# Two-layer transformer trunk: differential and stick-breaking attention, mixture of experts

A Trainium2 kernel in Tile, and a series of changes to it. Each change is traced through the code, then its result is given.

The kernel runs two layers over 512 tokens of width 1024: differential attention in layer 0, stick-breaking attention in layer 1, each followed by 32 experts with 64 places each and a loop for overflowing tokens. Weights stream from HBM through the 16 pieces of `slots`, handed out by `alloc`, `fetch` and `release`; `split_weights` turns each projection piece into a high and a low part in `rslots` for the matmuls. Adaptive-norm projections are computed in pieces between the attention steps (`ada_later`) and go to the DRAM tiles `mods`, from which shifts, scales and gates are read back. `Line` interleaves projection units with attention, keeping two weight pieces open. Data dependencies are ordered in the order of the code, and `behind` adds edges for priority.

## The inputs

The reference program's inputs, by name, type and shape:

~~~text
x: float32 [1, 512, 1024]
c: float32 [1, 1024]
norm1_g: float32 [2, 1024]
norm2_g: float32 [2, 1024]
ada_w: float32 [2, 1024, 6144]
ada_b: float32 [2, 6144]
diff_w_in: float32 [1, 1024, 3072]
diff_w_out: float32 [1, 1024, 1024]
diff_lambda_q1: float32 [1, 64]
diff_lambda_k1: float32 [1, 64]
diff_lambda_q2: float32 [1, 64]
diff_lambda_k2: float32 [1, 64]
diff_subln_g: float32 [1, 128]
sb_w_in: float32 [1, 1024, 3072]
sb_w_out: float32 [1, 1024, 1024]
router_group_w: float32 [2, 1024, 4]
router_group_b: float32 [2, 4]
router_expert_w: float32 [2, 1024, 32]
router_expert_b: float32 [2, 4, 8]
expert_w_gate: float32 [2, 32, 1024, 512]
expert_w_up: float32 [2, 32, 1024, 512]
expert_w_down: float32 [2, 32, 512, 1024]
final_norm_g: float32 [1024]
~~~

## The kernel

This version passes the check below. Parts that the changes do not touch are left out, as marked.

~~~python
from collections import deque
from contextlib import ExitStack
import concourse.bass as bass
import concourse.tile as tile
from concourse import mybir
from concourse.masks import make_identity
from concourse._compat import with_exitstack
F32 = mybir.dt.float32
F32R = mybir.dt.float32r
I32 = mybir.dt.int32
AF = mybir.ActivationFunctionType
ALU = mybir.AluOpType
AX = mybir.AxisListType
PSUM = bass.MemoryType.PSUM
DRAM = bass.MemoryType.DRAM
P = 128
S = 512
NT = S // P
D = 1024
KB = D // P
NE = 32
F = 512
CAP = 64
NXB = 15
BIG = 1e30
NF = 16
NR = 8
def _bc(ap, shape):
    return ap.broadcast_to(shape)
@with_exitstack
def trunk_kernel(ctx: ExitStack, tc: tile.TileContext, io):
    nc = tc.nc
    pe, act, dve, pool = nc.tensor, nc.scalar, nc.vector, nc.gpsimd
    const = ctx.enter_context(tc.tile_pool(name="const", bufs=1))
    big = ctx.enter_context(tc.tile_pool(name="big", bufs=1))
    small = ctx.enter_context(tc.tile_pool(name="small", bufs=2))
    ps = ctx.enter_context(tc.tile_pool(name="ps", bufs=1, space=PSUM))
    dram = ctx.enter_context(tc.tile_pool(name="dram", bufs=1, space=DRAM))
    class Ring:
        def __init__(self, aps):
            self.aps, self.k = aps, -1
        def __call__(self):
            self.k += 1
            return self.aps[self.k % len(self.aps)]
    banks = ps.tile([P, 8, 512], F32, name="banks")
# ... lines 46 to 49 left out
    slots = big.tile([P, NF, 2048], F32, name="slots")
    rslots = big.tile([P, NR, 2048], F32R, name="rslots")
# ... lines 52 to 55 left out
    state = {"reserve": 0}
    def alloc(n=1):
        assert len(free) >= n, (len(free), n)
        return [free.popleft() for _ in range(n)]
# ... lines 60 to 67 left out
    def release(ss):
        free.extend(ss)
        pump()
    def reserve(n):
        state["reserve"] = n
        pump()
    def fetch():
        while True:
            if not loaded:
                while not free and not loaded and (later or ada_ends):
                    ada_later()
                if not loaded:
                    emit(free.popleft())
            s, ada = loaded.popleft()
            if ada is None:
                return s
            later.append((s, ada))
    def ada_later(most=1, end=None):
        if ada_ends and (end is None or len(ada_ends) == end):
            ada_ends.popleft()()
        for _ in range(min(most, len(later))):
            if len(ada_ends) > 1:
                break
            s, ada = later.popleft()
            ada_step(s, *ada)
    def sl(s):
        return slots[:, s, :]
    def parts_of(tile_, ss, width):
        return [tile_[:, s, width * k:width * k + width] for s in ss for k in range(2048 // width)]
    R_HI, R_LO, R_W = (0, 1), (2, 3), (4, 5, 6, 7)
    R_ROWS, R_RING = 4, (5, 6, 7)
    def rs_(s):
        return rslots[:, s, :]
    def queue_load(src, shape=None, ada=None, pieces=1):
        def go(dst):
            w = 2048 // pieces
# ... lines 104 to 122 left out
    def ex_views(l):
        g = io["expert_w_gate"][l].rearrange("e (p kb) f -> e p (kb f)", p=P)
        u = io["expert_w_up"][l].rearrange("e (p kb) f -> e p (kb f)", p=P)
        d = io["expert_w_down"][l].rearrange("e (p fb) c -> e p (fb c)", p=P)
        return g, u, d
    def q_experts(l):
        for pr in range(NE // 2):
            for v in ex_views(l):
                for hf in range(2):
                    for e in (2 * pr, 2 * pr + 1):
                        queue_load(v[e][:, 2048 * hf:2048 * (hf + 1)], pieces=2 if pr in (0, 1, NE // 2 - 1) else 1)
    ADA_AFTER = ((0, 2, 3, 3, 2, 2, 2, 2, 2, 2, 2, 2),
                 (0, 0, 0, 3, 3, 3, 3, 4, 0, 0, 0, 0))
    WIN = [io["diff_w_in"][0], io["sb_w_in"][0]]
    WOUT = [io["diff_w_out"][0], io["sb_w_out"][0]]
    for kb in range(KB):
        q_ada(0, 0, kb)
    for l in range(2):
        thirds = ((0, 1), (0, 2), (1, 0)) if l == 0 else ((1, 1), (1, 2))
        chunks = deque((ll, t, kb) for ll, t in thirds for kb in range(KB))
        for g in range(4):
            for n, part in enumerate(part_order(l, g)):
                q_win(WIN[l], g, part)
                for _ in range(min(ADA_AFTER[l][3 * g + n], len(chunks))):
                    q_ada(*chunks.popleft())
        for j in range(4):
# ... lines 149 to 152 left out
    def behind(inst, *others):
        for other in others:
            tc.add_manual_dep(inst.ins, other.ins.name, no_sync, reason="lesser work comes later")
    x_sl = alloc(2)
    x_v = io["x"].rearrange("o (t p) d -> p (o t) d", p=P)
    consts = const.tile([P, 732], F32, name="consts")
# ... lines 159 to 165 left out
    pump()
    def xt(ss, i):
        return slots[:, ss[i // 2], 1024 * (i % 2):1024 * (i % 2) + 1024]
    ident = consts[:, 0:128]
    make_identity(nc, ident)
    ones_r = const.tile([P, P], F32R, name="ones_r")
# ... lines 172 to 182 left out
    negd = const.tile([P, S], F32, name="negd")
# ... lines 184 to 204 left out
    grow = const.tile([32, P], F32, name="grow")
# ... lines 206 to 211 left out
    def router_loads(l, *order):
        w = const.tile([P, KB, 40], F32, name="wr")
# ... lines 214 to 218 left out
        b = const.tile([1, 40], F32, name="rb")
# ... lines 220 to 223 left out
    def late_loads():
# ... lines 225 to 231 left out
        lsum = small.tile([P, 2], F32, name="lsum")
# ... lines 233 to 242 left out
    mods = [dram.tile([3, 2048], F32, name=f"mods{l}") for l in range(2)]
    def ada_prepare(l, t, *order):
        bias = const.tile([P, 512], F32, name="adab")
# ... lines 246 to 284 left out
    def ada_end(l, t):
# ... lines 286 to 288 left out
        if (l, t) in ((1, 0), (1, 2)):
            release([acc_sl.pop()])
    def ada_flush(last, keep=0):
        while True:
            if keep and pending[0][1] is None:
# ... lines 294 to 300 left out
    def ada_columns(l, t, link=lambda inst: inst):
# ... lines 302 to 305 left out
        cols = const.tile([P, 4, 4], F32, name=f"cols{t}", bufs=2 if t == 0 else 1)
# ... lines 307 to 312 left out
    def ada_half(l, t, half):
        return mods[l][t, 1024 * half:1024 * half + 1024]
    def ada_columns_perm(l, t, half, name):
        at = 676 + 16 * l + 8 * (t // 2)
        cols = consts[:, at:at + KB]
        nc.scalar.dma_start(cols, ada_half(l, t, half).rearrange("(p kb) -> p kb", kb=KB))
        if t == 2:
            g = consts[:, 716 + 8 * l:724 + 8 * l]
            nc.scalar.dma_start(g, io["norm2_g"][l].rearrange("(p kb) -> p kb", kb=KB))
            dve.scalar_tensor_tensor(cols, cols, 1.0, g, op0=ALU.add, op1=ALU.mult)
        return cols
    def ada_rows(l, t, half, dst):
        nc.scalar.dma_start(dst, _bc(ada_half(l, t, half).rearrange("(o c) -> o c", o=1), [P, D]))
    def row_sumsq(x_ap, junk, out):
        act.activation(junk, x_ap, AF.Square, accum_out=out)
    def rstd_of(ssq, n, eps, cnt):
        r = small.tile([P, n], F32, name="rstd")
# ... lines 330 to 333 left out
    def newton(r, ssq, eps, n, cnt):
        t = small.tile([P, n], F32, name=f"nwt{n}")
# ... lines 336 to 339 left out
    def norm_transposed(xs, dst, ring4):
        ssq = small.tile([P, NT], F32, name="ssq")
# ... lines 342 to 371 left out
    def norm_modulate_tile(i, xs, cols, ring4, ring2):
        ssq = small.tile([P, 1], F32, name="ssqt")
# ... lines 374 to 395 left out
    wk = [0]
    def split_weights(s, hold=None):
        hs, ls = R_W[2 * (wk[0] % 2)], R_W[2 * (wk[0] % 2) + 1]
        wk[0] += 1
        for hf in range(2):
            cs_ = slice(1024 * hf, 1024 * hf + 1024)
            i = act.activation(rs_(hs)[:, cs_], sl(s)[:, cs_], AF.Copy)
            j = dve.tensor_tensor(rs_(ls)[:, cs_], sl(s)[:, cs_], rs_(hs)[:, cs_].bitcast(F32), op=ALU.subtract)
            if hold:
                if hold[0]:
                    behind(i, hold[0])
                behind(j, hold[1])
        release([s])
        return hs, ls
    def rT(ss, kb, tok=slice(0, S)):
        return rs_(ss[kb // 4])[:, 512 * (kb % 4) + tok.start:512 * (kb % 4) + tok.stop]
    class Line:
        def __init__(self, units, holds):
            self.units, self.todo, self.holds = deque(), deque(), holds
            self.left, self.w, self.open = {}, {}, 0
            for key, unit in units:
                self.add(key, unit)
        def split(self, n=2):
            while self.todo and self.open < n:
                key = self.todo.popleft()
                self.w[key] = split_weights(fetch(), self.holds.get(key))
                self.open += 1
        def add(self, key, unit):
            if key not in self.left:
                self.left[key] = 0
                self.todo.append(key)
            self.left[key] += 1
            self.units.append((key, unit))
        def run(self, n=1):
            for _ in range(n):
                self.split()
                key, unit = self.units.popleft()
                unit(*self.w[key])
                self.left[key] -= 1
                self.open -= not self.left[key]
    def qkv_views(qkv_sl, g):
        half = slice(1024 * (g % 2), 1024 * (g % 2) + 1024)
        q = sl(qkv_sl[0])[:, half].rearrange("p (c t) -> p c t", c=2)
        k = sl(qkv_sl[1])[:, half].rearrange("p (c t) -> p c t", c=2)
        v = sl(qkv_sl[2])[:, half].rearrange("p (t c) -> p t c", t=NT)
        return q, k, v
    def qkv_units(l, g, qkv_sl, order, link):
        def columns_unit(part, c, hs, ls):
            q, k, _ = qkv_views(qkv_sl, g)
# ... lines 445 to 472 left out
    def oT_block(oT_sl, hb):
        return sl(oT_sl[hb // 4])[:, 512 * (hb % 4):512 * (hb % 4) + 512]
    class Diff:
        def __init__(self, qkv_sl, oT_sl, work):
            self.qkv_sl, self.oT_sl = qkv_sl, oT_sl
            w = [sl(s) for s in work]
            def maps(ap):
                return ap.rearrange("p (m t) -> p m t", m=2)
            self.se = (maps(w[0][:, 0:1792]), maps(w[1][:, 0:768]))
            self.aT = (w[1][:, 768:1664], w[1][:, 1664:2048])
            self.bias = Ring([w[2][:, 512 * n:512 * n + 512] for n in range(2)])
            self.o1 = [w[2][:, 512 * n:512 * n + 512].rearrange("p (t e) -> p t e", t=NT) for n in (2, 3)]
            self.junk = w[3][:, 0:P]
            self.inv, self.now, self.ssq = {}, None, None
        def scores(self, n, lower):
            g, c = divmod(n, 2)
            q, k, _ = qkv_views(self.qkv_sl, g)
            if lower:
                pts = [banks[:, 2:4, :]] * 2
                blocks = ((1, 0, 0), (0, 256, 256))
            else:
                pts = [banks[:, 2:4, :], banks[:, 4:6, :]]
                blocks = ((3, 0, 0), (2, 512, 0))
                self.inv[n] = small.tile([P, 2, 2, 2], F32, name="inv")
                self.now = self.bias()
                act.activation(self.now, negd, AF.Copy, scale=-2.0 ** -(n + 1))
            se, inv, bias = self.se[lower], self.inv[n][:, lower], self.now
            for pt, (qb, at, p0) in zip(pts, blocks):
                kl = P * (qb + 1)
                for m in range(2):
                    ms = slice(64 * m, 64 * m + 64)
                    chain(pe.matmul(pt[:, m, p0:p0 + kl], lhsT=q[ms, c, P * qb:P * qb + P], rhs=k[ms, c, 0:kl],
                                    start=True, stop=True))
            st = small.tile([P, 2, 2, 2], F32, name="st")
            low, tot = st[:, 0], st[:, 1]
            for j, (pt, (qb, at, p0)) in enumerate(zip(pts, blocks)):
                kl = P * (qb + 1)
                for m in range(2):
                    s_ = se[:, m, at:at + kl]
                    dve.tensor_tensor_reduce(s_, pt[:, m, p0:p0 + kl], bias[:, S - kl:S], op0=ALU.add,
                                             op1=ALU.min, scale=1.0, scalar=3e38, accum_out=low[:, j, m:m + 1])
                    act.activation(s_, s_, AF.Exp, scale=-1.0, bias=low[:, j, m:m + 1], accum_out=tot[:, j, m:m + 1])
            dve.reciprocal(inv, tot)
            coef = small.tile([P, 2], F32, name="coef")
            dve.scalar_tensor_tensor(coef, tot[:, :, 0], neglam, inv[:, :, 1], op0=ALU.mult, op1=ALU.mult)
            for j, (qb, at, _) in enumerate(blocks):
                kl = P * (qb + 1)
                dve.scalar_tensor_tensor(se[:, 0, at:at + kl], se[:, 1, at:at + kl], coef[:, j:j + 1],
                                         se[:, 0, at:at + kl], op0=ALU.mult, op1=ALU.add)
# ... lines 522 to 532 left out
        def values(self, n):
            g, c = divmod(n, 2)
            v = qkv_views(self.qkv_sl, g)[2]
            pov = banks[:, 7, :].rearrange("p (t e) -> p t e", t=NT)
            for qb in (3, 2, 1, 0):
                for kb in range(qb + 1):
                    if qb > 1:
                        aT, b = self.aT[0], 2 * kb + qb - 2 if kb < 3 else 6
                    else:
                        aT, b = self.aT[1], qb + kb
                    chain(pe.matmul(pov[:, qb, :], lhsT=aT[:, P * b:P * b + P], rhs=v[:, kb, P * c:P * c + P],
                                    start=(kb == 0), stop=(kb == qb)))
            if c == 0:
                self.ssq = small.tile([P, 8], F32, name="ssq8")
            o1, inv = self.o1[c], self.inv[n]
            for h in range(2):
                ov = o1[:, 2 - 2 * h:4 - 2 * h, :][:, ::-1, :]
                pv = pov[:, 2 - 2 * h:4 - 2 * h, :][:, ::-1, :]
                dve.tensor_tensor(ov, pv, _bc(inv[:, h, :, 0:1], [P, 2, P]), op=ALU.mult)
            for qb in range(NT):
                act.activation(self.junk, o1[:, qb, :], AF.Square, accum_out=self.ssq[:, 4 * c + qb:4 * c + qb + 1])
        def finish(self, ns):
            c0, cnt = ns[0] % 2, 4 * len(ns)
            ssq = self.ssq[:, 4 * c0:4 * c0 + cnt]
            rs = small.tile([P, 8], F32, name="rs8")[:, 0:cnt]
            act.activation(rs, ssq, AF.Sqrt, scale=1.0 / P, bias=eps5[:, 0:1])
            dve.reciprocal(rs, rs)
            newton(rs, ssq, 1e-5, cnt, P)
            for k, n in enumerate(ns):
                o1 = self.o1[n % 2]
                r = rs[:, 4 * k:4 * k + 4].rearrange("p (t o) -> p t o", o=1)
                (dve if n > 5 else pool).tensor_tensor(o1, o1, _bc(r, [P, NT, P]), op=ALU.mult)
# ... lines 565 to 571 left out
    class Stick:
        def __init__(self, qkv_sl, oT_sl, work):
            self.qkv_sl, self.oT_sl = qkv_sl, oT_sl
            w = [sl(s) for s in work]
            def heads(ap):
                return ap.rearrange("p (h t) -> p h t", h=2)
            self.sg = (heads(w[0][:, 0:1792]), heads(w[3][:, 0:768]))
            self.fx = (heads(w[1][:, 0:1792]), heads(w[3][:, 768:1536]))
            self.aT = (heads(w[2][:, 0:1792]), (w[3][:, 1536:1920], w[2][:, 1792:2048], w[3][:, 1920:2048]))
            for fx, ends in zip(self.fx, ((512, 896), (256, 384))):
                for e in ends:
                    pool.memset(fx[:, :, e - 1:e], 1.0)
        def scores(self, n, lower):
            g, c = divmod(n, 2)
            q, k, _ = qkv_views(self.qkv_sl, g)
            if lower:
                pts = [banks[:, 2:4, :]] * 2
                blocks = ((1, 0, 0), (0, 256, 256))
            else:
                pts = [banks[:, 2:4, :], banks[:, 4:6, :]]
                blocks = ((3, 0, 0), (2, 512, 0))
            sg, fx = self.sg[lower], self.fx[lower]
            for pt, (qb, at, p0) in zip(pts, blocks):
                kl = P * (qb + 1)
                for hh in range(2):
                    ms = slice(64 * hh, 64 * hh + 64)
                    chain(pe.matmul(pt[:, hh, p0:p0 + kl], lhsT=q[ms, c, P * qb:P * qb + P], rhs=k[ms, c, 0:kl],
                                    start=True, stop=True))
            for pt, (qb, at, p0) in zip(pts, blocks):
                kl = P * (qb + 1)
                act.activation(fx[:, :, at:at + kl - 1], pt[:, :, p0 + 1:p0 + kl], AF.Sigmoid, scale=-1.0)
                first = int(qb == 0)
                late = fx[:, :, at + kl - P - 1 + first:at + kl - 1]
                pool.affine_select(out=late, in_=late, pattern=[[0, 2], [-1, P - first]], compare_op=ALU.is_gt,
                                   fill=1.0, base=-first, channel_multiplier=1)
            for pt, (qb, at, p0) in zip(pts, blocks):
                kl = P * (qb + 1)
                act.activation(sg[:, :, at:at + kl], pt[:, :, p0:p0 + kl], AF.Sigmoid)
                diag = sg[:, :, at + kl - P:at + kl]
                pool.affine_select(out=diag, in_=diag, pattern=[[0, 2], [-1, P]], compare_op=ALU.is_gt, fill=0.0,
                                   base=0, channel_multiplier=1)
            for qb, at, _ in blocks:
                kl = P * (qb + 1)
                for hh in range(2):
                    f = fx[:, hh, at:at + kl - 1][:, ::-1]
                    dve.tensor_tensor_scan(f, f, f, 1.0, op0=ALU.mult, op1=ALU.bypass)
                dve.tensor_tensor(sg[:, :, at:at + kl], sg[:, :, at:at + kl], fx[:, :, at:at + kl], op=ALU.mult)
# ... lines 619 to 641 left out
        def values(self, n):
            g, c = divmod(n, 2)
            v = qkv_views(self.qkv_sl, g)[2]
            po = banks[:, 7, :]
            h0, h1, h2 = self.aT[1]
            lower = ((h0[:, 0:256], h1), (h0[:, 256:384], h2))
            steps = [(kb, 256 if kb < 3 else 384, [self.aT[0][:, hh, 256 * kb:256 * kb + (256 if kb < 3 else P)]
                                                   for hh in range(2)], kb == 0, kb == 2) for kb in (0, 1, 3, 2)]
            steps += [(kb, P * kb, lower[kb], kb == 0, kb == 1) for kb in range(2)]
            for kb, t0, aT, start, stop in steps:
                for hh in range(2):
                    hs = slice(64 * hh, 64 * hh + 64)
                    chain(pe.matmul(po[hs, t0:t0 + aT[hh].shape[-1]], lhsT=v[:, kb, P * c + 64 * hh:P * c + 64 * hh + 64],
                                    rhs=aT[hh], start=start, stop=stop))
            act.activation(oT_block(self.oT_sl, n), po, AF.Copy)
    def router_prepare(l, wr, rb):
        c1, c2 = columns[l, 1], columns[l, 2]
        wra = const.tile([P, KB, 40], F32, name="wra")
        for jj in range(2):
            dve.tensor_tensor(wra[:, 4 * jj:4 * jj + 4, :], wr[:, 4 * jj:4 * jj + 4, :],
                              _bc(c2[:, :, jj:jj + 1], [P, 4, 40]), op=ALU.mult)
        pb = o_ps()
        for kb in range(KB):
            chain(pe.matmul(pb[0:1, 0:40], lhsT=c1[:, kb % 4, 2 + kb // 4:3 + kb // 4], rhs=wr[:, kb, :],
                            start=(kb == 0), stop=(kb == KB - 1)))
        row = small.tile([1, 40], F32, name="rrow", bufs=1)
        dve.tensor_tensor(row, pb[0:1, 0:40], rb, op=ALU.add)
        yield
        pb = o_ps()
        chain(pe.matmul(pb[:, 0:40], lhsT=ones[0:1, :], rhs=row, start=True, stop=True))
        rbias = const.tile([P, 40], F32, name="rbias")
        dve.tensor_copy(rbias, pb[:, 0:40])
        yield wra, rbias
# ... lines 675 to 681 left out
    def split_block(xo_sl, hb):
        c_ = slice(512 * (hb % 4), 512 * (hb % 4) + 512)
        hi = rs_(R_HI[hb // 4])[:, c_]
        act.activation(hi, oT_block(xo_sl, hb), AF.Copy)
        dve.tensor_tensor(rs_(R_LO[hb // 4])[:, c_], oT_block(xo_sl, hb), hi.bitcast(F32), op=ALU.subtract)
    def out_proj(xs, g1, router, w2, first, second, tp0):
        wra, rbias = router
        st = dict(
            ssq=small.tile([P, NT, 2], F32, name="ssq2", bufs=1),
            lg=small.tile([P, NT, 40], F32, name="logits", bufs=1),
            both=small.tile([P, NT, NE], F32, name="both", bufs=1),
            mem=small.tile([P, NT, 2, NE], F32, name="mem", bufs=1),
            rank=small.tile([P, NT, NE], F32, name="rank", bufs=1),
            sid=consts[:, 708:716].rearrange("p (a t) -> p a t", a=2),
        )
        for n in range(2):
            if n == 1:
                st["acc"] = [sc_ps(), sc_ps()]
            for i in range(NT):
                xi = xt(xs, i)
                pt = second(i) if n else first(i)
                tmp = w2()
                dve.tensor_tensor(tmp, pt, g1[:, 512 * n:512 * n + 512], op=ALU.mult)
                xn = xi[:, 512 * n:512 * n + 512]
                dve.tensor_tensor(xn, tmp, xn, op=ALU.add)
                act.activation(tmp, xn, AF.Square, accum_out=st["ssq"][:, i, n:n + 1])
                pa = tp_ps() if n else tp0()
                for kk in range(4):
                    pe.transpose(pa[:, kk, :], xn[:, P * kk:P * kk + P], ident)
                xTc = w2().rearrange("p (kb t) -> p kb t", kb=4)
                act.activation(xTc, pa, AF.Copy)
                pl = pa.rearrange("p k t -> p (k t)")[:, 0:40]
                if n == 1:
                    pe.matmul(pl, lhsT=ident, rhs=st["lg"][:, i, :], start=True, stop=False)
                for kk in range(4):
                    lmm = pe.matmul(pl, lhsT=xTc[:, kk, :], rhs=wra[:, 4 * n + kk, :], start=(n + kk == 0),
                                    stop=(kk == 3))
                if n == 0:
                    dve.tensor_copy(st["lg"][:, i, :], pl)
                if n == 1:
                    if i:
                        dispatch_tile(st["acc"], sbs[0], i - 1, lmm)
                    route_tile(i, xi, pl, rbias, st, w2)
        dispatch_tile(st["acc"], sbs[0], NT - 1, lmm)
        return st
    def route_tile(i, xi, pl, rbias, st, w2):
        ssq = small.tile([P, 1], F32, name="ssqt")
# ... lines 729 to 738 left out
        rk = small.tile([P, 5, 8], F32, name="rk")
        dve.tensor_reduce(rk, d, axis=AX.X, op=ALU.add)
        rke = rk[:, 1:5, :]
        ohg = small.tile([P, 4, 1], F32, name="ohg")
        dve.tensor_scalar(ohg, rk[:, 0:1, 0:4].rearrange("p o g -> p g o"), 0.5, None, op0=ALU.is_lt)
        ohb = _bc(ohg, [P, 4, 8])
        both = st["both"][:, i, :]
        base = st.get("base", e64)
        dve.scalar_tensor_tensor(both.rearrange("p (g e) -> p g e", g=4), rke, 1.5, ohb, op0=ALU.is_lt, op1=ALU.mult)
        for c in range(2):
            dve.scalar_tensor_tensor(st["mem"][:, i, c, :].rearrange("p (g e) -> p g e", g=4), rke, float(c), ohb,
                                     op0=ALU.is_equal, op1=ALU.mult)
        pr = banks[:, 7, P * i:P * i + NE]
        pe.matmul(pr, lhsT=ident, rhs=base, start=True, stop=False)
        ranked = pe.matmul(pr, lhsT=upper, rhs=both, start=False, stop=True)
        pos = small.tile([P, NE], F32, name="pos")
        dve.scalar_tensor_tensor(pos, pr, 0.5 - CAP, e64, op0=ALU.add, op1=ALU.is_gt)
        dve.scalar_tensor_tensor(pos, pos, 4096.0, pr, op0=ALU.mult, op1=ALU.add)
        sp = small.tile([P, 2, NE], F32, name="sp")
        dve.tensor_tensor(sp, st["mem"][:, i], _bc(pos.rearrange("p (o e) -> p o e", o=1), [P, 2, NE]), op=ALU.mult)
        dve.tensor_reduce(st["sid"][:, :, i], sp, axis=AX.X, op=ALU.add)
        picked = []
        if i < NT - 1:
            pc = banks[:, 7, P * i + 64:P * i + 64 + NE]
            behind(pe.matmul(pc, lhsT=ones, rhs=both, start=True, stop=True), ranked)
            st["base"] = small.tile([P, NE], F32, name="base")
            dve.tensor_tensor(st["base"], pc, base, op=ALU.add)
        picked.append(pick(st["sid"], i, 0, sbs[0], w2))
        behind(dve.tensor_copy(st["rank"][:, i, :], pr), picked[0])
        xv = xi.rearrange("p (q kb) -> p kb q", kb=KB)
        for k2 in range(2):
            ks = slice(4 * k2, 4 * k2 + 4)
            def part(s):
                return rs_(s).rearrange("p (kb t) -> p kb t", kb=4)[:, :, P * i:P * i + P]
            hh, hl = part(R_HI[k2]), part(R_LO[k2])
            act.activation(hh, xv[:, ks, :], AF.Identity, scale=r[:, 0:1])
            lo = dve.scalar_tensor_tensor(hl, xv[:, ks, :], r[:, 0:1], hh.bitcast(F32), op0=ALU.mult, op1=ALU.subtract)
            behind(lo, *picked)
    def pick(sid, i, qd, sb, w2):
        t = w2()[:, 0:256]
        if qd == 0:
            s0, s1 = sid[:, 0, i:i + 1], sid[:, 1, i:i + 1]
        else:
            s0, s1 = sid[:, qd, 0, i:i + 1], sid[:, qd, 1, i:i + 1]
        dve.tensor_scalar(t, iota_f, s0, None, op0=ALU.is_equal)
        return dve.scalar_tensor_tensor(sb[:, i, :], iota_f, s1, t, op0=ALU.is_equal, op1=ALU.add)
    def dispatch_tile(acc, sb, i, first):
        ts = slice(P * i, P * i + P)
        for r in (R_HI, R_LO):
            for kb in range(KB):
                po = acc[kb // 4][:, (kb // 2) % 2, 256 * (kb % 2):256 * (kb % 2) + 256]
                behind(pe.matmul(po, lhsT=rT(r, kb, ts), rhs=sb[:, i, :], start=(i == 0 and r == R_HI and kb % 2 == 0),
                                 stop=(i == NT - 1 and r == R_LO and kb % 2 == 1)), first)
    def modulated(hTe, kb, src, ap, shp):
        act.activation(hTe[:, kb, :], src, AF.Identity, scale=ap[:, kb:kb + 1], bias=shp[:, kb:kb + 1])
    def col(ap):
        return ap.rearrange("p (t o) -> p t o", o=1)
    def token_rows(values, dgs, rows, order=(), linked=False):
        for c in range(2):
            dg, by = dgs()
# ... lines 799 to 805 left out
    def route_weights(st, w2, md):
        def sm(name, shape, dt=F32):
            return small.tile([P] + shape, dt, name=name, bufs=1)
# ... lines 809 to 831 left out
    def route_overflow(st, w2):
        def sm(name, shape, dt=F32):
            return small.tile([P] + shape, dt, name=name, bufs=1)
# ... lines 835 to 846 left out
        nb = small.tile([1, 1], I32, name="nb", bufs=1)
        dve.tensor_copy(nb, xe[0:1, NE - 1:NE])
        return nx, xe, nb
    def overflow_slots(st, nx, xe, w2):
        def sm(name, shape, dt=F32):
            return small.tile([P] + shape, dt, name=name, bufs=1)
# ... lines 853 to 858 left out
        be = small.tile([1, NXB], I32, name="be", bufs=1)
# ... lines 860 to 864 left out
        off, isx = (w2()[:, 0:NT * NE].rearrange("p (t e) -> p t e", t=NT) for _ in range(2))
        def bc(ap):
            return _bc(ap.rearrange("p (o e) -> p o e", o=1), [P, NT, NE])
        dve.tensor_tensor(off, st["rank"], bc(dx), op=ALU.add)
        dve.scalar_tensor_tensor(isx, st["rank"], 0.5 - CAP, bc(e64), op0=ALU.add, op1=ALU.is_gt)
        dve.tensor_tensor(off, off, isx, op=ALU.mult)
        sidx = small.tile([P, 2, NT], F32, name="sidx", bufs=1)
# ... lines 872 to 876 left out
    def act_mul(pg, rows_, w2):
        hid = w2()
        silu[:] = [act.activation(hid[rows_, :], pg[rows_, 0, :], AF.Silu)]
        dve.tensor_tensor(hid[rows_, :], hid[rows_, :], pg[rows_, 1, :], op=ALU.mult)
        return hid
    def hid_transposed(hid, n, w2, link=lambda inst: inst):
# ... lines 883 to 888 left out
        return hidT
    def scaled(pd, slotw, g2, n, nn, y):
        dve.scalar_tensor_tensor(y[0:n, :], pd[0:n, nn, :], slotw[0:n, 0:1], g2[0:n, 512 * nn:512 * nn + 512],
                                 op0=ALU.mult, op1=ALU.mult)
        return y
    def scaled_parts(pd, slotw, g2, w2, r2):
        parts = []
        for nn in range(2):
# ... lines 897 to 901 left out
        return parts
    def combine(group, xs, i, nn):
        pt = mm_ps()
        for n, (sT, parts) in enumerate(group):
            for part in range(2):
                chain(pe.matmul(pt, lhsT=sT[:, P * i:P * i + P], rhs=parts[nn][part], start=(n + part == 0),
                                stop=(n == len(group) - 1 and part == 1)))
        xn = xt(xs, i)[:, 512 * nn:512 * nn + 512]
        dve.tensor_tensor(xn, pt, xn, op=ALU.add)
    linked = []
    def chain(inst):
        behind(inst, *linked)
        linked[:] = [inst]
        return inst
    def overflow(l, st, ovf, wt, xs, g2, ap, shp, rows):
        nx, xe, nb = ovf
        g_, u_, d_ = ex_views(l)
        n = CAP
        own = alloc(5)
        bufs, wo = own[0:2], Ring(parts_of(slots, own[2:5], 512))
        nbv = nc.values_load(nb[0:1, 0:1], min_val=0, max_val=NXB,
                             skip_runtime_bounds_check_because="at most 15 blocks follow from 1024 places")
        with tc.If(nbv > 0):
            be, sidx = overflow_slots(st, nx, xe, wo)
            token_rows(lambda c, i: sidx[:, c, i:i + 1], lambda: (wo(), ones), rows)
            pcol = small.tile([P, 1], F32, name="pcol", bufs=1)
            dve.tensor_copy(pcol, iota_p[:, 0:1])
            with tc.For_i(0, nbv, 1) as bi:
                ev = nc.values_load(be[0:1, bass.ds(bi, 1)], engines=[mybir.EngineType.SP], min_val=0, max_val=NE - 1,
                                    skip_runtime_bounds_check_because="clamped to the last expert")
                def load(v, hf, s):
                    nc.sync.dma_start(sl(s).rearrange("p (o c) -> p o c", o=1),
                                      v[bass.ds(ev, 1)].rearrange("o p c -> p o c")[:, :, 2048 * hf:2048 * (hf + 1)])
                sc_ = [wo().rearrange("p (t s) -> p t s", t=NT) for _ in range(2)]
                sb = wo().rearrange("p (t s) -> p t s", t=NT)
# ... lines 937 to 951 left out
                slotw = small.tile([P, 1], F32, name="slotw")
# ... lines 953 to 990 left out
    def experts(l, st, xs, g2, hte_sl, w2, r2, ap, shp, rows, wrows):
# ... lines 992 to 1014 left out
        def slot_weights(pr):
            sw = small.tile([P, 2], F32, name="sw")
# ... lines 1017 to 1019 left out
            slotw = small.tile([P, 1], F32, name="slotw")
            dve.tensor_tensor(slotw, sw[:, 0:1], sw[:, 1:2], op=ALU.add)
            return slotw
        def slot_tokens(pr):
            sT, t = r2(), w2()
            dve.tensor_scalar(t, rows[0].bitcast(F32), iota_p[:, pr:pr + 1], None, op0=ALU.is_equal)
            dve.scalar_tensor_tensor(sT, rows[1].bitcast(F32), iota_p[:, pr:pr + 1], t, op0=ALU.is_equal, op1=ALU.add)
            return sT
        def gate_up(pr):
            pg = sc_ps()
            for w in range(2):
# ... lines 1031 to 1055 left out
        for pr in range(np_):
            if pr == np_ - 1:
                reserve(5)
            pg = gate_up(pr)
            if pr == 0:
                wt = route_weights(st, w2, md)
                token_rows(lambda c, i: st["sid"][:, c, i:i + 1], lambda: (r2(), ones_r), rows, (md,), True)
                token_rows(lambda c, i: wt[:, i, c:c + 1], lambda: (w2(), ones), wrows, (), True)
                sidq = small.tile([P, nq, 2, NT], F32, name="sidq", bufs=1)
                for qd in range(nq):
                    behind(dve.tensor_scalar(sidq[:, qd], st["sid"], float(-256 * qd), None, op0=ALU.add), md)
                ovf = route_overflow(st, w2)
            hid = act_mul(pg, slice(0, P), w2)
            units = []
            if pr % 2 and pr < np_ - 1:
                units = [lambda k2=k2: dispatch(k2) for k2 in range(KB // 2)]
            elif pr:
                done, group = group, []
                units = [lambda i=i, nn=nn: combine(done, xs, i, nn) for i in range(NT) for nn in range(2)]
            half = len(units) // 2
            for u in units[:half]:
                u()
            hidT = hid_transposed(hid, P, w2, chain)
            for u in units[half:]:
                u()
            pd = down(hidT)
            slotw = slot_weights(pr)
            group.append((slot_tokens(pr), scaled_parts(pd, slotw, g2, w2, r2)))
            if pr % 2 == 0 and pr < np_ - 2:
                for i in range(NT):
                    pick(sidq, i, pr // 2 + 1, sb, w2)
        overflow(l, st, ovf, wt, xs, g2, ap, shp, rows)
        act.activation(small.tile([P, 1], F32, name="table"), eps6, AF.Sqrt)
        def last(i):
            for nn in range(2):
                combine(group, xs, i, nn)
        return last
    sbs = [None]
    x2d = dram.tile([S, D], F32, name="x2d")
    for l in range(2):
        if l == 0:
            xsrc = x_v
        else:
            xsrc = x2d.rearrange("(t p) d -> p t d", p=P)
            xo_sl = alloc(2)
            work_sl = alloc(4)
        w4 = Ring(parts_of(slots, work_sl[0:3], 1024))
        w2 = Ring(parts_of(slots, work_sl[3:4], 512))
        if l == 0:
            ada_flush((0, 0), 2)
            neglam, sgc = late_loads()
            norm_transposed(x_sl, xo_sl, w4)
        else:
            for i in range(NT):
                last(i)
                nc.sync.dma_start(xsrc[:, i, :], xt(x_sl, i))
                anchor[:] = norm_modulate_tile(i, x_sl, columns[1, 0], w4, w2)
        reserve(4)
        release(x_sl)
        if l == 0:
            reserve(4)
        qkv_sl = alloc(3)
        acc_sl.extend(alloc(1))
        reserve(0)
        units = []
        for g in range(4):
            parts = part_order(l, g)
            if l == 0:
                order = [(part, n) for part in parts for n in range(2)]
            elif g == 0:
                order = ((2, 0), (2, 1), (0, 0), (1, 0), (0, 1), (1, 1))
            else:
                order = ((0, 0), (1, 0), (0, 1), (1, 1), (2, 0), (2, 1))
            units.append((g, order))
        linked.clear()
        holds = {(0, 2): (None, diags[1]), (0, 0): anchor} if l else {}
        line = Line([u for g, order in units for u in qkv_units(l, g, qkv_sl, order, chain)], holds)
        line.split(1)
        if l == 0:
            modulate_split(columns[0, 0], xo_sl)
        router_in = router_loads(l, *anchor[1:])
        mixer = (Stick if l else Diff)(qkv_sl, xo_sl, work_sl)
        def out_unit(pts_, places, kbs, link):
            def unit(hs, ls):
                for i in places:
                    out_piece(pts_[i], i, kbs, hs, ls, link)
            return unit
        pts = [mm_ps(), mm_ps(), banks[:, 6, :], banks[:, 2, :]]
        pts2 = {} if l else {0: banks[:, 4, :], 1: banks[:, 5, :]}
        begun = tuple(pts2)
        if l == 0:
            steps = [(0, (0, 1), range(4)), (0, (2,), range(4)), (1, (0, 1, 2), (4,)), (1, (0, 1, 2), (5,)),
# ... lines 1148 to 1153 left out
        for i in range(NT):
            if i not in begun:
                line.add(("o", 2), out_unit(pts2, (i,), range(4), lambda inst: inst))
            line.add(("o", 3), out_unit(pts2, (i,), range(4, KB), lambda inst: inst))
        def first(i):
            line.run()
            return pts[i]
        def second(i):
            if i not in begun:
                pts2[i] = mm_ps()
                line.run()
            line.run()
            return pts2[i]
        line.run(4 if l else 3)
        for n in range(8):
            mixer.scores(n, 0)
            ada_later(2, 2)
            if n:
                mixer.values(n - 1)
            if n == 6:
                preparing = router_prepare(l, *router_in)
                reserve(2)
            if n == 7:
                assert not later and not ada_ends
                for hb in (6,) if l else range(6):
                    split_block(xo_sl, hb)
            if l == 0 and n in (2, 4, 6, 7):
                mixer.finish((6,) if n == 7 else (n - 2, n - 1))
            line.run(2 if l and n == 7 else 1)
            mixer.scores(n, 1)
            ada_later(1, 1)
            if n == 6:
                next(preparing)
                ap, shp = ada_columns_perm(l, 2, 0, "ap"), ada_columns_perm(l, 1, 1, "shp")
            line.run(2 if l == 0 and n == 7 else 1)
            mixer.transposes(0, 4)
            if n == 6:
                router = next(preparing)
            ada_later(1, 0)
            while n == 6 and (later or ada_ends):
                ada_later()
            if l == 0 and n in (2, 4, 6, 7):
                mixer.finish_transposes((6,) if n == 7 else (n - 2, n - 1), (7,) if n == 7 else (6, 7))
            if l and n == 6:
                for hb in range(6):
                    split_block(xo_sl, hb)
            if n == 7:
                x_sl = alloc(2)
                reserve(0)
                for s2 in range(2):
                    nc.sync.dma_start(sl(x_sl[s2]).rearrange("p (t d) -> p t d", t=2), xsrc[:, 2 * s2:2 * s2 + 2, :])
            if l == 0 or n < 7:
                line.run()
            mixer.transposes(1, (4 if l else 3) if n == 7 else 6)
        line.run()
        mixer.values(7)
        if l == 0:
            mixer.finish((7,))
            line.run(2)
            split_block(xo_sl, 6)
            line.run()
            mixer.finish_transposes((7,), (3,))
            split_block(xo_sl, 7)
        else:
            split_block(xo_sl, 7)
            line.run()
        reserve(1)
        release(qkv_sl + xo_sl)
        r_sl = alloc(1)
        reserve(0)
        g1, g2 = sl(r_sl[0])[:, 0:1024], sl(r_sl[0])[:, 1024:2048]
        ada_rows(l, 1, 0, g1)
        ada_rows(l, 2, 1, g2)
        w2 = Ring(parts_of(slots, work_sl[0:4], 512))
        sbs[0] = const.tile([P, 1024], F32R, name="hot").rearrange("p (t s) -> p t s", t=NT)
        tp0 = Ring([banks[:, b, :].rearrange("p (k t) -> p k t", k=4) for b in ((4, 5) if l else (3,))])
        st = out_proj(x_sl, g1, router, w2, first, second, tp0)
        r2 = Ring(parts_of(rslots, R_RING, 512))
        reserve(2)
        release(work_sl[1:4])
        hte_sl = alloc(1)
        reserve(0)
        w2 = Ring(parts_of(slots, work_sl[0:1], 512))
        rows, wrows = parts_of(rslots, (R_ROWS,), 512)[0:2], parts_of(slots, r_sl, 512)[0:2]
        last = experts(l, st, x_sl, g2, hte_sl, w2, r2, ap, shp, rows, wrows)
        reserve(8)
        release(hte_sl + r_sl + work_sl[0:1])
    gs = alloc(1)
    gf = sl(gs[0])[:, 0:1024]
    nc.sync.dma_start(gf, _bc(io["final_norm_g"].rearrange("(o d) -> o d", o=1), [P, D]))
    ov = io["out"].rearrange("o (t p) d -> p (o t) d", p=P)
    w4 = Ring(parts_of(slots, alloc(2), 1024))
    for i in range(NT):
        last(i)
        ssq = small.tile([P, NT], F32, name="ssq")
        t = w4()
        row_sumsq(xt(x_sl, i), t, ssq[:, 0:1])
        r = rstd_of(ssq, 1, 1e-6, D)
        n = 2 if i == NT - 1 else 1
        for c in range(n):
            cs_ = slice(D // n * c, D // n * c + D // n)
            dve.scalar_tensor_tensor(t[:, cs_], xt(x_sl, i)[:, cs_], r[:, 0:1], gf[:, cs_], op0=ALU.mult, op1=ALU.mult)
            nc.sync.dma_start(ov[:, i, cs_], t[:, cs_])
_INS = ["x", "c", "norm1_g", "norm2_g", "ada_w", "ada_b", "diff_w_in", "diff_w_out", "diff_lambda_q1",
        "diff_lambda_k1", "diff_lambda_q2", "diff_lambda_k2", "diff_subln_g", "sb_w_in", "sb_w_out",
        "router_group_w", "router_group_b", "router_expert_w", "router_expert_b", "expert_w_gate",
        "expert_w_up", "expert_w_down", "final_norm_g"]
_OUT = (1, 512, 1024)
def kernel(**inputs):
# ... lines 1263 to 1267 left out
    for name in _INS:
        a = _np.ascontiguousarray(inputs[name])
        arrays[f"in_{name}_dram"] = a
        io[name] = nc.dram_tensor(f"in_{name}_dram", a.shape, mybir.dt.from_np(a.dtype), kind="ExternalInput").ap()
    io["out"] = nc.dram_tensor("out_0_dram", _OUT, F32, kind="ExternalOutput").ap()
# ... lines 1273 to 1277 left out
~~~

## The check

Each version is built for the chip and then run in the instruction-level simulator with its race detector on. The run must end, and the outputs must be finite and agree with the reference within bounds. A version can fail by a data race (a PSUM bank conflict among them), a semaphore race, a deadlock, NaN or inf, wrong values, a read of memory that it has not written, or a refusal by the build. The simulator fills memory that was never written with NaN and refuses most reads of bytes that still belong to an earlier tile. Tile gives a tile its slot at its first write; tiles of one tag take their slots in the order in which the code first writes them, while other ready work may be reordered; a deadlock over slots is found when the kernel is built.

## Change 1, to the kernel above

~~~diff
--- before.py
+++ after.py
@@ -407,6 +407,12 @@
                 behind(j, hold[1])
         release([s])
         return hs, ls
+    wout_sl = {}
+    def scale_output(j, g1):
+        g = g1[:, 512 * (j // 2):512 * (j // 2) + 512].rearrange("p (o c) -> p o c", o=1)
+        for hf in range(2):
+            w = sl(wout_sl[j])[:, 1024 * hf:1024 * hf + 1024].rearrange("p (k c) -> p k c", k=2)
+            dve.tensor_tensor(w, w, _bc(g, [P, 2, 512]), op=ALU.mult)
     def rT(ss, kb, tok=slice(0, S)):
         return rs_(ss[kb // 4])[:, 512 * (kb % 4) + tok.start:512 * (kb % 4) + tok.stop]
     class Line:
@@ -418,7 +424,8 @@
         def split(self, n=2):
             while self.todo and self.open < n:
                 key = self.todo.popleft()
-                self.w[key] = split_weights(fetch(), self.holds.get(key))
+                s = wout_sl[key[1]] if key[0] == "o" else fetch()
+                self.w[key] = split_weights(s, self.holds.get(key))
                 self.open += 1
         def add(self, key, unit):
             if key not in self.left:
@@ -684,7 +691,7 @@
         hi = rs_(R_HI[hb // 4])[:, c_]
         act.activation(hi, oT_block(xo_sl, hb), AF.Copy)
         dve.tensor_tensor(rs_(R_LO[hb // 4])[:, c_], oT_block(xo_sl, hb), hi.bitcast(F32), op=ALU.subtract)
-    def out_proj(xs, g1, router, w2, first, second, tp0):
+    def out_proj(xs, router, w2, first, second, tp0):
         wra, rbias = router
         st = dict(
             ssq=small.tile([P, NT, 2], F32, name="ssq2", bufs=1),
@@ -700,11 +707,9 @@
             for i in range(NT):
                 xi = xt(xs, i)
                 pt = second(i) if n else first(i)
-                tmp = w2()
-                dve.tensor_tensor(tmp, pt, g1[:, 512 * n:512 * n + 512], op=ALU.mult)
                 xn = xi[:, 512 * n:512 * n + 512]
-                dve.tensor_tensor(xn, tmp, xn, op=ALU.add)
-                act.activation(tmp, xn, AF.Square, accum_out=st["ssq"][:, i, n:n + 1])
+                dve.tensor_tensor(xn, pt, xn, op=ALU.add)
+                act.activation(w2(), xn, AF.Square, accum_out=st["ssq"][:, i, n:n + 1])
                 pa = tp_ps() if n else tp0()
                 for kk in range(4):
                     pe.transpose(pa[:, kk, :], xn[:, P * kk:P * kk + P], ident)
@@ -1164,6 +1169,18 @@
                 line.run()
             line.run()
             return pts2[i]
+        wout_sl.clear()
+        def claim_output():
+            r_sl = alloc(1)
+            reserve(0)
+            for j in range(4):
+                wout_sl[j] = fetch()
+            reserve(2)
+            g1, g2 = sl(r_sl[0])[:, 0:1024], sl(r_sl[0])[:, 1024:2048]
+            ada_rows(l, 1, 0, g1)
+            scale_output(0, g1)
+            scale_output(1, g1)
+            return r_sl, g1, g2
         line.run(4 if l else 3)
         for n in range(8):
             mixer.scores(n, 0)
@@ -1172,16 +1189,19 @@
                 mixer.values(n - 1)
             if n == 6:
                 preparing = router_prepare(l, *router_in)
-                reserve(2)
             if n == 7:
                 assert not later and not ada_ends
                 for hb in (6,) if l else range(6):
                     split_block(xo_sl, hb)
             if l == 0 and n in (2, 4, 6, 7):
                 mixer.finish((6,) if n == 7 else (n - 2, n - 1))
+            if l and n == 6:
+                r_sl, g1, g2 = claim_output()
             line.run(2 if l and n == 7 else 1)
             mixer.scores(n, 1)
             ada_later(1, 1)
+            if l == 0 and n == 6:
+                r_sl, g1, g2 = claim_output()
             if n == 6:
                 next(preparing)
                 ap, shp = ada_columns_perm(l, 2, 0, "ap"), ada_columns_perm(l, 1, 1, "shp")
@@ -1197,7 +1217,11 @@
             if l and n == 6:
                 for hb in range(6):
                     split_block(xo_sl, hb)
+            if n == 4:
+                reserve(1)
             if n == 7:
+                scale_output(2, g1)
+                scale_output(3, g1)
                 x_sl = alloc(2)
                 reserve(0)
                 for s2 in range(2):
@@ -1217,17 +1241,12 @@
         else:
             split_block(xo_sl, 7)
             line.run()
-        reserve(1)
         release(qkv_sl + xo_sl)
-        r_sl = alloc(1)
-        reserve(0)
-        g1, g2 = sl(r_sl[0])[:, 0:1024], sl(r_sl[0])[:, 1024:2048]
-        ada_rows(l, 1, 0, g1)
         ada_rows(l, 2, 1, g2)
         w2 = Ring(parts_of(slots, work_sl[0:4], 512))
         sbs[0] = const.tile([P, 1024], F32R, name="hot").rearrange("p (t s) -> p t s", t=NT)
         tp0 = Ring([banks[:, b, :].rearrange("p (k t) -> p k t", k=4) for b in ((4, 5) if l else (3,))])
-        st = out_proj(x_sl, g1, router, w2, first, second, tp0)
+        st = out_proj(x_sl, router, w2, first, second, tp0)
         r2 = Ring(parts_of(rslots, R_RING, 512))
         reserve(2)
         release(work_sl[1:4])
~~~

The change multiplies the gate `g1` into the four output-weight slots, claimed early by `claim_output`, instead of into the projected rows in `out_proj`. Two things are to be checked: whether each slot in `wout_sl` is claimed and scaled exactly once by its own columns of `g1` before `split_weights` reads it, and whether `free` can supply every `alloc` and `fetch` while those slots are held.

`Line` keeps two keys open, and `order` names each part twice. `claim_output` follows 22 runs in both layers: 3 + 18 + 1 in layer 0, 4 + 18 in layer 1. All twelve input parts are fetched by then, so its four `fetch()` calls return output pieces 0 to 3, and run 23 first opens `("o", 0)`, after `scale_output(0, g1)` and `scale_output(1, g1)`. `g1` reads the third `(l, 1)`, the first queued in each layer, whose ends `ada_later` has popped by n == 4. Pieces 0 and 1 serve `pts`, 2 and 3 `pts2`, so `512 * (j // 2)` picks the right half of `g1`. `("o", 2)` opens once `("o", 0)` has served place 3, whose `banks[:, 2, :]` `mixer.scores(7, 1)` still fills. The next runs in layer 0 serve place 2 and piece 1; layer 1 has one, which splits before its unit. Pieces 2 and 3 are scaled first.

Of 16 slots, `xo_sl`, `work_sl`, `qkv_sl` and the accumulator hold 10. `reserve(1)` keeps one for `alloc(1)`; four pieces make 15. `fetch` runs `ada_later()` while nothing is free or loaded. After `reserve(2)` the splits draw no slot and return pieces 0 and 1, so `alloc(2)` is served.

Verdict: it passes the check.

Result: the version passed the check.

## Change 2, on top of change 1

~~~diff
--- before.py
+++ after.py
@@ -1178,6 +1178,7 @@
             reserve(2)
             g1, g2 = sl(r_sl[0])[:, 0:1024], sl(r_sl[0])[:, 1024:2048]
             ada_rows(l, 1, 0, g1)
+            ada_rows(l, 2, 1, g2)
             scale_output(0, g1)
             scale_output(1, g1)
             return r_sl, g1, g2
~~~

The change adds a load of `g2` through `ada_rows(l, 2, 1, g2)` inside `claim_output`, while the later load after the release of `qkv_sl` and `xo_sl` remains. Two things are to be checked: whether the second half of `mods[l][2]` has been written in both layers when the added load reads it, and whether the two writes of `g2` are ordered with each other and with its readers.

Layer 1 queues 16 ada chunks: 3, 3, 3, 3 and 4 behind parts 3 to 7, the last eight for `(1, 2)`. The final four reach `later` when part 8 is fetched, in run 16, at the end of n == 3. Six slots lie outside `xo_sl`, `work_sl`, `qkv_sl` and the accumulator, so `fetch` itself steps chunks only until five remain. n == 4 steps 2 + 1 + 1, and chunk 16 comes no sooner than n == 5's `ada_later(2, 2)`, behind that call's own pop.

The `end` arguments pop a third's two entries in turn: `ada_later(2, 2)` at length 2, `ada_later(1, 1)` at length 1. At n == 6 the first pops the first entry, `claim_output` follows, whose four fetches find their pieces loaded and so pop nothing, and `ada_later(1, 1)`, which finishes `mods[1]`, comes later. The added read is traced ahead of that write, so it broadcasts 1024 unwritten values to 128 partitions: NaN.

The two writes of `g2` overlap and keep their written order, and the second refills all 1024 columns before `scaled` reads them. A chip would be unharmed; the simulator's NaN rule is broken.

Verdict: it produces NaN or inf.

Result: the version produced NaN or inf.

~~~text
NonfiniteError: mods1_113 has 131072 nan elements, 100%
~~~

## Change 3, on top of change 1

~~~diff
--- before.py
+++ after.py
@@ -1242,7 +1242,6 @@
             split_block(xo_sl, 7)
             line.run()
         release(qkv_sl + xo_sl)
-        ada_rows(l, 2, 1, g2)
         w2 = Ring(parts_of(slots, work_sl[0:4], 512))
         sbs[0] = const.tile([P, 1024], F32R, name="hot").rearrange("p (t s) -> p t s", t=NT)
         tp0 = Ring([banks[:, b, :].rearrange("p (k t) -> p k t", k=4) for b in ((4, 5) if l else (3,))])
~~~

The change removes the call `ada_rows(l, 2, 1, g2)` that follows the release of `qkv_sl` and `xo_sl`. Two things are to be checked: whether `g2` is filled with the second half of `mods[l][2]` by some other instruction before `scaled_parts` and `overflow` read it, and whether `wrows`, cut from the same slot `r_sl`, leaves the columns of `g2` alone.

`claim_output` cuts `g2` as `sl(r_sl[0])[:, 1024:2048]` and issues one load, `ada_rows(l, 1, 0, g1)`, which fills columns 0 to 1023. The removed `ada_rows(l, 2, 1, g2)` was the load of the other 1024 columns in the version it starts from. `g2` still goes to `experts(l, st, x_sl, g2, ...)`. Its slot came from `free`, to which `split_weights` returns slots through `release([s])` once a weight piece has been split. So the columns hold finite numbers of an earlier load, and since they lie in the same tile `slots`, the read is not refused.

`wrows` is `parts_of(slots, r_sl, 512)[0:2]`, columns 0 to 1023: it replaces `g1`, whose work ended with `scale_output(3, g1)`, and leaves columns 1024 to 2047 as they were.

`scaled` multiplies `pd[0:n, nn, :]` by `slotw` and by `g2[0:n, 512 * nn:512 * nn + 512]`. Both halves of every expert output thus take a stale factor in place of the gate, and `combine` adds the product to `x_sl` in both layers. The output is finite and wrong.

Verdict: it gives wrong values.

Result: the version gave wrong values.

~~~text
output 0 (1, 512, 1024): relative error 1.048e+00 (under 2e-2 is asked for); farthest at (0, 360, 287): -16.78420066833496 for 12.346135139465332
~~~
